# A change to a kernel

A Trainium2 kernel in raw Bass. Each change is traced through the code before it is run; then its result is given, and at the end why.

## The inputs

From the reference program:

~~~python
D_MODEL = 1024
BATCH = 1
SEQ = 256
DEPTH = 1
F32 = jnp.float32
EPS = 1e-6
PLE_DIM = 256
A_HEADS = 8
A_HEAD_DIM = 64
A_WIDTH = A_HEADS * A_HEAD_DIM
MOBA_BLOCK = 256
MOBA_TOPK = 3
MOBA_QCHUNK = 16
SSD_D_INNER = D_MODEL
SSD_HEAD_DIM = 64
SSD_HEADS = SSD_D_INNER // SSD_HEAD_DIM
SSD_GROUPS = 2
SSD_D_STATE = 128
SSD_CONV = 4
SSD_CHUNK = 256
SSD_CONV_DIM = SSD_D_INNER + 2 * SSD_GROUPS * SSD_D_STATE
MOE_GROUPS = 4
MOE_EXPERTS_PER_GROUP = 4
MOE_EXPERTS = MOE_GROUPS * MOE_EXPERTS_PER_GROUP
MOE_TOPK = 2
MOE_D_FF = 512
OFF_Q = 0
OFF_K = OFF_Q + A_WIDTH
OFF_V = OFF_K + A_WIDTH
OFF_Z = OFF_V + A_WIDTH
OFF_XBC = OFF_Z + SSD_D_INNER
OFF_DT = OFF_XBC + SSD_CONV_DIM
OFF_GA = OFF_DT + SSD_HEADS
OFF_GB = OFF_GA + D_MODEL
IN_DIM = OFF_GB + D_MODEL
HEAD_DIM = 64
QBLOCK = 128
EPS_2 = 1e-5
SWA_HEADS = 8
SWA_KV_HEADS = 2
SWA_WINDOW = 128
DIFF_HEADS = 4
NSA_HEADS = 8
NSA_KV_HEADS = 2
CMP_BLOCK = 32
CMP_STRIDE = 16
CMP_HIDDEN = 256
SEL_BLOCK = 64
SEL_TOPN = 16
def setup_inputs(seed=0):
    out = dict(first_inputs(seed))
    for name, value in second_inputs(seed + 1).items():
        if name != "x":
            out[name + "_2"] = value
    return out
def setup_inputs(seed=0):
    import zlib
    import numpy as np
    out = dict(_drawn_inputs(seed))
    spreads = {}
    factors = {'d_skip': 3.87,
     'ssd_norm_g': 2.725,
     'b_rg': 64.0,
     'b_re': 7.096,
     'b_in_2': 4.597,
     'sinks_2': 6.363,
     'diff_lambda_2': 5.271,
     'diff_subln_g_2': 2.838,
     'cmp_pos_2': 8.0,
     'cmp_b1_2': 40.077,
     'cmp_b2_2': 31.769,
     'router_b_2': 5.079,
     'exp_b1_2': 8.0,
     'exp_b2_2': 8.0,
     'ffn_norm_g': 3.987}
    for name, (base, spread) in spreads.items():
        noise = np.random.default_rng([zlib.crc32(name.encode()), seed]).standard_normal(out[name].shape)
        drawn = base * np.exp(spread * noise) if base else spread * noise
        out[name] = jnp.asarray(drawn.astype(out[name].dtype))
    for name, factor in factors.items():
        out[name] = (out[name] * factor).astype(out[name].dtype)
    return out
~~~

## The kernel

This version passes the check below. Parts that the changes do not touch are left out, as marked.

~~~python
from contextlib import ExitStack
import numpy as np
P = 128
T = 256
NT = T // P
D = 1024
KD = D // P
RING = 6
PASS = 4
SLOT = 4096
BIG = 1e30
R_BIG = 12484
# ... lines 13 to 16 left out
def build(nc, a):
# ... lines 18 to 24 left out
    W1, W2 = layouts()
    NE1, NE2 = 16, 32
    ctx = ExitStack()
    with ctx:
        sems = {}
        def sem(name):
            if name not in sems:
                sems[name] = ctx.enter_context(nc.semaphore(name))
            return sems[name]
# ... lines 34 to 37 left out
        XT = sb("x_T", KD * T).rearrange("p (k t) -> p k t", k=KD)
        r_mix = sb("r_mix", 2048)
        XN = r_mix.rearrange("p (t n) -> p t n", t=NT)
# ... lines 41 to 45 left out
        ident = sb("ident", P)
# ... lines 47 to 60 left out
        modT = sb("mod_T", 32)
        eps = sb("eps", 2)
        dtb, alog, dsk = sb("dt_bias_b", 16), sb("a_log_b", 16), sb("d_skip_b", 16)
# ... lines 64 to 67 left out
        cb2 = sb("cmp_b2_b", 64)
# ... lines 69 to 82 left out
        r_big = sb("r_big", R_BIG)
# ... lines 84 to 91 left out
        O1 = take(1024).rearrange("p (t n) -> p t n", t=2)
        silz = take(2048).rearrange("p (t n) -> p t n", t=2)
# ... lines 94 to 96 left out
        xs = r_big[:, 0:2048].rearrange("p (t n) -> p t n", t=2)
        xdt = XN
        Y = xbcP.rearrange("p c t -> p (c t)")[:, 0:2048].rearrange("p (t n) -> p t n", t=2)
        Mt = cvT.rearrange("p c t -> p (c t)").rearrange("p (b h n) -> p b h n", b=2, h=4)
        OT = r_big[:, 2048:3072].rearrange("p (c t) -> p c t", c=4)
        sg = r_big[:, 3072:4096].rearrange("p (t n) -> p t n", t=2)
        MRG1 = r_at.rearrange("p (t n) -> p t n", t=NT)
        AT1 = r_mix.rearrange("p (k t) -> p k t", k=KD)
# ... lines 105 to 117 left out
        HID = take(2048).rearrange("p (b n) -> p b n", b=2)
        GS = take(1024)
        SG = take(1024)
        US = take(1024)
# ... lines 122 to 124 left out
        HIDF = HID.rearrange("p b n -> p (b n)")
        HTF = HIDT.rearrange("p b n -> p (b n)")
        GSG = r_big[:, 7168:9216]
# ... lines 128 to 162 left out
        fill_bank = 512
        G12 = sb("mod_gates", 2048).rearrange("p (g n) -> p g n", g=2)
# ... lines 165 to 167 left out
        growA = G12[:, 0]
# ... lines 169 to 171 left out
        ps = [pairs[:, 1024 * i:1024 * i + 1024] for i in range(4)]
        def blk(w, r0, nk, c0, n):
            return w[r0:r0 + nk * P, c0:c0 + n].rearrange("(t p) n -> p t n", p=P)
        items, item_at = [], {}
        def item(name, w, r0, nk, c0, n):
            item_at[name] = len(items)
# ... lines 178 to 197 stand in the diff
            item(f"wo{h}", a["w_out"][0], 0, KD, 512 * h, 512)
        n_front1 = len(items)
        moe1_slot = n_front1 % RING
# ... lines 201 to 211 left out
        for nm, c0, n in (("qa", W2["qa"], 512), ("kva", W2["kva"], 256), ("qb", W2["qb"], 512), ("kb", W2["kb"], 512),
                          ("vb", W2["vb"], 512), ("qc", W2["qc"], 512), ("kvc", W2["kvc"], 256),
                          ("kvs", W2["kvc"] + 256, 256), ("kvw", W2["kvw"], 256)):
# ... lines 215 to 232 left out
        assert base_exp2 % RING == 0
        steps = {}
        seq = []
        def step(name, *names):
# ... lines 237 to 246 stand in the diff
        step("md10", "md4", "md5")
        step("nt0", "nt1", "qa", "ka", "va", "qb", "kb", "vb", "qc", "kc", "ksl", "vsl", "kwn", "vwn", "gn")
# ... lines 249 to 255 stand in the diff
        for i in range(12):
            last_step_of_item[f"mod{i}"] = f"md{i}"
        for b in range(3):
            last_step_of_item[f"wb{b}"] = f"y{b}1"
        for h in range(2):
            last_step_of_item[f"gm2{h}"] = f"g2{h}"
        def done_value(name):
            n = steps[name] + 1
            return n if steps[name] < n_s1 else n + 3 * n1_exp
        base_pd2 = len(seq) + 3 * n1_exp
        PD = sem("products_done")
        pair_free = [sem("pair0_free"), sem("pair1_free")]
        gate_free, up_free = sem("gate_psum_free"), sem("up_psum_free")
        slot_loaded = [sem(f"slot{i}_loaded") for i in range(RING)]
        def pair(name):
            return ps[steps[name] % 2]
# ... lines 272 to 281 left out
        n_att1 = len(chunks)
# ... lines 283 to 308 left out
        fill_total = len(fill_units) * N_FILL
# ... lines 310 to 319 stand in the diff
            return slopes(4)[h // 2] if kind == "diff" else slopes(8)[h]
# ... lines 321 to 325 left out
        ss_s = st[:, 36:52]
# ... lines 327 to 389 left out
        def _(sp):
            loads = {}
            def load(dst, src, s="vectors_loaded"):
                loads[s] = loads.get(s, 0) + 1
                sp.dma_start(dst, src).then_inc(sem(s), 16)
            def ring_load(j, ap, nk, n, wait):
                if wait is not None:
                    sp.wait_ge(PD, wait)
                s = j % RING
                dst = ring[:, s * SLOT:s * SLOT + nk * n].rearrange("p (t n) -> p t n", t=nk)
# ... lines 400 to 406 stand in the diff
                read_at.append(done_value(last_step_of_item[nm]) if nm in last_step_of_item else None)
# ... lines 408 to 442 left out
            starts = [(W2["qa"], 512), (W2["kva"], 256), (W2["qb"], 512), (W2["kb"], 512), (W2["vb"], 512),
                      (W2["qc"], 512), (W2["kvc"], 512), (W2["kvw"], 256), (W2["gn"], 24)] + \
# ... lines 445 to 450 stand in the diff
            wd = a["w_down"][0].rearrange("e f d -> (e f) d")
            def expert1(slot, kind, e, wait):
                w, nk, n = ((wg, KD, 512), (wu, KD, 512), (wd, 4, 1024))[kind]
                sp.wait_ge(PD, wait)
                src = w[bass.ds(e * (nk * P), nk * P), :].rearrange("(t p) n -> p t n", p=P)
                dst = ring[:, slot * SLOT:(slot + 1) * SLOT].rearrange("p (t n) -> p t n", t=nk)
                sp.dma_start(dst, src).then_inc(slot_loaded[slot], 16)
            j = n_front1
            def pair1(i, wait_of):
                for k in range(6):
                    expert1((j + k) % RING, k % 3, 2 * i + k // 3, wait_of(k))
            pair1(0, lambda k: read_at[j + k - RING])
# ... lines 463 to 469 stand in the diff
                     a["b_in_2"][0:1, c0:c0 + n], "p_loaded")
# ... lines 471 to 478 left out
            for k, (ap, nk, n) in enumerate(front2):
                last = base_mid + k - RING
                if last in filled_at:
                    sp.wait_ge(sem("fill_done"), filled_at[last])
# ... lines 483 to 487 left out
            def expert2(slot, part, e, wait):
                sp.wait_ge(PD, wait)
                if part < 4:
                    src, nk = w1e[bass.ds(e * D + 2 * P * part, 2 * P), :], 2
                else:
                    src, nk = w2e[bass.ds(e * D + 512 * (part - 4), 512), :], 4
                dst = ring[:, slot * SLOT:(slot + 1) * SLOT].rearrange("p (t n) -> p t n", t=nk)
                sp.dma_start(dst, src.rearrange("(t p) n -> p t n", p=P)).then_inc(slot_loaded[slot], 16)
            j = base_exp2
            b1e = a["exp_b1_2"][0].rearrange("e (q n) -> (e q) n", q=4)
            def pair2(i, wait_of, first=False):
                for k in range(12):
                    if k % 6 == 0 and not first:
                        sp.wait_ge(PD, wait_of(k))
                        sp.dma_start(b1q[0:97:32, k // 6], b1e[bass.ds(8 * i + 4 * (k // 6), 4), :])\
                            .then_inc(sem(f"b1_loaded{k // 6}"), 16)
                    expert2((j + k) % RING, k % 6, 2 * i + k // 6, wait_of(k))
# ... lines 505 to 507 left out
            for t in range(NT):
                sp.wait_ge(sem("out_ready"), t + 1)
                sp.dma_start(a["out"][0, P * t:P * t + P, :], X[:, t]).then_inc(sem("stored"), 16)
            sp.wait_ge(sem("stored"), 16 * NT)
        @block.gpsimd
        def _(pool):
            cnt = [0]
            def link(ins):
                cnt[0] += 1
                ins.then_inc(sem("pool_step"), 1)
                pool.wait_ge(sem("pool_step"), cnt[0])
# ... lines 519 to 546 left out
            for name in ("ht11", "no11"):
                pool.wait_ge(PD, done_value(name))
                g.memset(YS, 0.0).then_inc(sem("ys_cleared"), 1)
        @block.scalar
        def _(act):
            s = nc.scalar
            cnt = {}
            def link(ins, name="act_step"):
                cnt[name] = cnt.get(name, 0) + 1
                ins.then_inc(sem(name), 1)
                act.wait_ge(sem(name), cnt[name])
            def products(name):
                act.wait_ge(PD, done_value(name))
            def freed(ins, name):
                ins.then_inc(pair_free[steps[name] % 2], 1)
                act.wait_ge(pair_free[steps[name] % 2], steps[name] // 2 + 1)
            def square_sums(src, dst, nseg, width, scr):
                for t in range(NT):
                    for g in range(nseg):
                        link(s.activation(scr, src[:, t, g * width:(g + 1) * width], ACT.Square,
                                          accum_out=dst[:, t * nseg + g:t * nseg + g + 1]))
            def rms(src, eps_col, name, nseg=1, width=D, scr=None):
                square_sums(src, ss_s, nseg, width, scr)
# ... lines 570 to 575 stand in the diff
                    s.copy(gates2[b, h][:, t], ps[3][:, fill_bank:fill_bank + 512]).then_inc(sem("fill_copied"), 1)
            def attention(c0, c1):
                for c in range(c0, c1):
# ... lines 579 to 584 left out
                    for h in range(4):
                        ins = s.activation(SC[:, b, h, 0:nk], SC[:, b, h, 0:nk], ACT.Exp, bias=nm_s[:, b, h:h + 1],
                                           accum_out=rs_s[:, b, h:h + 1])
# ... lines 588 to 594 left out
                    s.copy(PT[0:rows, b, 0:4 * nt], ps[2][0:rows, 0:512 * nt]).then_inc(sem("probsT_ready"), 1)
# ... lines 596 to 610 left out
            freed(s.mul(qT, ps[steps["q"] % 2], 0.125), "q")
            products("k")
# ... lines 613 to 625 stand in the diff
            act.wait_ge(sem("dt_raw"), 1)
            dr, dabs, dtt, dA, ncs = [ssd_small[:, 32 * k:32 * k + 32] for k in range(5)]
            link(s.activation(dabs, dr, ACT.Abs))
# ... lines 629 to 643 stand in the diff
            def row_root(r, t, eps_col):
                for h in range(2):
                    c = 2 * t + h
                    act.wait_ge(sem(f"resid{r}_half"), c + 1)
                    link(s.activation(sq_rows[r], X[:, t, 512 * h:512 * h + 512], ACT.Square,
                                      accum_out=half_s[:, c:c + 1]))
                    if h == 0:
                        link(s.activation(root_bias[:, t:t + 1], half_s[:, c:c + 1], ACT.Identity, scale=1.0 / D,
                                          bias=eps[:, eps_col:eps_col + 1]))
                link(s.activation(half_s[:, c:c + 1], half_s[:, c:c + 1], ACT.Sqrt, scale=1.0 / D,
                                  bias=root_bias[:, t:t + 1]), f"root{r}_ready")
# ... lines 655 to 664 left out
            def rows_of(b, e):
                got = ps[b - 1].rearrange("p (k s) -> p k s", k=KD)
                def body(w):
                    n = min(w, P)
                    act.wait_ge(sem(f"gathered{b}"), e + 1)
                    s.copy(XG[:, :, 0:n], got[:, :, 0:n]).then_inc(sem(f"xg_ready{b}"), 1)
                return body
            def turned(b, half, e, w):
                act.wait_ge(sem(f"hidden_turned{b}"), b * e + (half + 1))
                s.copy(HIDT[:, half, 0:4 * w], ps[2 - b][:, 0:4 * w]).then_inc(sem(f"hiddenT_ready{b}"), 1)
# ... lines 675 to 688 left out
            def outputs_and_picks(b, e, w, pd_down):
                n = 512 if b == 1 and w == H2 else 1024
                if b == 1 or w != T:
                    act.wait_ge(PD, pd_down)
                    s.copy(YS[:, 0:n], ps[2][:, 0:n]).then_inc(sem(f"ys_ready{b}"), 1)
                act.wait_ge(sem(f"pick_turned{b}"), e + 1)
                s.copy(pickT, ps[1][:, 0:256] if b == 1 else ps[0][:, 512:768]).then_inc(sem(f"pickT_ready{b}"), 1)
            act.wait_ge(sem("gathered1"), 1)
            by_size(act, size_of(act, 0), rows_of(1, 0))
            with looped(act, 0, n1_exp) as e:
                size, size_next = size_of(act, e), size_of(act, e + 1)
                def body(w):
                    act.wait_ge(PD, 3 * e + (n_s1 + 1))
                    act.wait_ge(sem("sg_free"), e + 1)
                    s.activation(SG[:, 0:4 * w], ps[0][:, 0:4 * w], ACT.Silu).then_inc(gate_free, 1)
# ... lines 704 to 731 left out
            for nm, dst in (("ka", ka), ("ksl", ksl), ("kwn", kwn)):
                products(nm)
                src = pair(nm)[:, 0:256]
# ... lines 735 to 822 left out
        def _(dve):
            v = nc.vector
            cnt = {}
            def link(ins, name="dve_step"):
                cnt[name] = cnt.get(name, 0) + 1
                ins.then_inc(sem(name), 1)
                dve.wait_ge(sem(name), cnt[name])
# ... lines 830 to 832 left out
            def products(name):
                dve.wait_ge(PD, done_value(name))
            def freed(ins, name):
                ins.then_inc(pair_free[steps[name] % 2], 1)
                dve.wait_ge(pair_free[steps[name] % 2], steps[name] // 2 + 1)
            n_rms = [0]
            def scale_rows(dst, nseg=1, width=D, src=None):
                n_rms[0] += 1
                dve.wait_ge(sem("rms_ready"), n_rms[0])
                link(v.reciprocal(ss_s[:, 0:NT * nseg], ss_s[:, 0:NT * nseg]))
                for t in range(NT):
                    for g in range(nseg):
                        link(v.tensor_scalar(dst[:, t, g * width:(g + 1) * width], src[:, t, g * width:(g + 1) * width],
                                             ss_s[:, t * nseg + g:t * nseg + g + 1], None, ALU.mult))
# ... lines 847 to 887 left out
            def outputs(c):
# ... lines 889 to 903 left out
                src = ps[3][:, out_bank(c):out_bank(c) + 4 * w].rearrange("p (h n) -> p h n", h=4)
# ... lines 905 to 915 left out
                        link(v.tensor_tensor(out=dst, in0=t2[:, :, 0], in1=t2[:, :, 1], op=ALU.add), "outputs_scaled")
                    else:
                        dst = Oc[:, qt, 256 * hc:256 * hc + 256]
                        link(v.tensor_tensor(out=dst, in0=dst, in1=t4, op=ALU.add), "outputs_scaled")
            def attention(c0, c1):
                for c in range(c0, c1):
                    bias_scores(c)
                    if c > c0:
                        outputs(c - 1)
                outputs(c1 - 1)
# ... lines 926 to 929 left out
            dve.wait_ge(pair_free[0], 1)
# ... lines 931 to 933 left out
            def mod_added(n):
                i = mods_early[n]
                part, h = i // 2, i % 2
                c0 = 8 * (part if part < 2 else part - 1) + 4 * h
                products(f"md{i}")
                freed(v.tensor_tensor(out=modT[:, c0:c0 + 4], in0=pair(f"md{i}")[:, 0:4], in1=VT[:, 92 + c0:96 + c0],
                                      op=ALU.add), f"md{i}")
            def weighted_rows(j, acc, name):
                dve.wait_ge(slot_loaded[j % RING], uses_before(j))
# ... lines 943 to 947 left out
            def mod_sums(n):
                weighted_rows(item_at[f"mod{mods_early[n]}"], mod_sum[:, n % 2], "mod_summed")
# ... lines 950 to 962 stand in the diff
                        tap = VT[:, 44 + 12 * k + c:45 + 12 * k + c]
                        if k == 0:
                            ins = v.tensor_scalar(cvT[:, c], xbcP[:, c, 0:T], tap, VT[:, 32 + c:33 + c], ALU.mult, ALU.add)
                        else:
# ... lines 967 to 972 stand in the diff
            products("dt")
            freed(v.tensor_tensor(out=dr.rearrange("p (t h) -> p t h", t=2),
# ... lines 975 to 980 stand in the diff
            link(v.scalar_tensor_tensor(out=d3[0], in0=d3[1], scalar=-1.0,
# ... lines 982 to 988 stand in the diff
                products(f"xsT{k}")
                freed(v.tensor_copy(xs[:, :, 256 * k:256 * k + 256],
                                    pair(f"xsT{k}")[:, 0:512].rearrange("p (t n) -> p t n", t=2)), f"xsT{k}")
            link(v.tensor_tensor(out=xdt.rearrange("p t (h n) -> p t h n", n=64),
                                 in0=xs.rearrange("p t (h n) -> p t h n", n=64),
                                 in1=d3[1].unsqueeze(3).broadcast_to([P, 2, 16, 64]), op=ALU.mult), "xdt_ready")
            products("cs")
# ... lines 996 to 1003 stand in the diff
                if g >= 2:
                    dve.wait_ge(sem("ssd_heads_done"), g - 1)
                S4 = pair(f"cb{g}").rearrange("p (r j t) -> p j r t", r=2, j=2)
                for h in range(4):
                    hh = 4 * g + h
                    link(v.scalar_tensor_tensor(out=Mt[:, b, h, 0:256], in0=S4[:, h // 2, h % 2], scalar=ncs[:, hh:hh + 1],
                                                in1=MK[:, 0], op0=ALU.add, op1=ALU.add))
                    ins = v.scalar_tensor_tensor(out=Mt[:, b, h, 256:384], in0=S4[:, h // 2, h % 2, 128:256],
                                                 scalar=ncs[:, 16 + hh:17 + hh], in1=MK[:, 1, 128:256],
                                                 op0=ALU.add, op1=ALU.add)
                    if h < 3:
                        link(ins)
                freed(ins, f"cb{g}")
                flag("decay_biased")
            def times_g(g):
                b = g % 2
                gg = g // 2
                dve.wait_ge(sem("decay_exp"), g + 1)
                link(v.tensor_tensor(out=Mt[:, b, :, 0:256], in0=Mt[:, b, :, 0:256],
# ... lines 1023 to 1053 stand in the diff
                products(f"b{h}")
# ... lines 1055 to 1064 stand in the diff
                link(v.memset(comb0[:, :, 0:1], before_all))
                link(v.memset(sizes[0:1, :], 0))
# ... lines 1067 to 1272 left out
                ins = v.tensor_tensor(out=rows, in0=pair("c0")[64 + 32 * j:94 + 32 * j, 0:256], in1=rows, op=ALU.add)
# ... lines 1274 to 1438 left out
        def _(pe):
            mm = nc.tensor.matmul
            def begin(name):
                m = steps[name]
                if m >= 2:
                    pe.wait_ge(pair_free[m % 2], m // 2)
                return ps[m % 2]
            def slot_of(j, nk, n=None):
                n = n or SLOT // nk
                return ring[:, (j % RING) * SLOT:(j % RING) * SLOT + nk * n].rearrange("p (t n) -> p t n", t=nk)
            def slot(j, nk, n=None):
                pe.wait_ge(slot_loaded[j % RING], uses_before(j))
                return slot_of(j, nk, n)
            def all_free(name):
                for q in range(2):
                    pe.wait_ge(pair_free[q], (steps[name] - q) // 2 + 1)
            def lin_T(name, w, xT, nct, nk=KD, c0=0):
                out = begin(name).rearrange("p (c t) -> p c t", t=T)
                for ct in range(nct):
                    for k in range(nk):
                        ins = mm(out[:, ct], w[:, k, c0 + P * ct:c0 + P * ct + P], xT[:, k], start=(k == 0),
                                 stop=(k == nk - 1))
                ins.then_inc(PD, 1)
            def lin_N(name, w, xT, n, nk=KD, c0=0, bias=None):
                out = begin(name).rearrange("p (t n) -> p t n", t=NT)
                for t in range(NT):
                    for k in range(nk):
                        ins = mm(out[:, t, 0:n], xT[:, k, P * t:P * t + P], w[:, k, c0:c0 + n], start=(k == 0),
                                 stop=(k == nk - 1 and bias is None))
                    if bias is not None:
                        r, bc = bias
                        ins = mm(out[:, t, 0:n], ones[r:r + 1, 0:P], brow[r:r + 1, bc:bc + n], start=False, stop=True)
                ins.then_inc(PD, 1)
            def transposes(name, src, k0, n=4):
                out = begin(name).rearrange("p (c t) -> p c t", t=T)
                for k in range(n):
                    for t in range(NT):
                        ins = nc.tensor.transpose(out[:, k, P * t:P * t + P], src[:, t, P * (k0 + k):P * (k0 + k) + P],
                                                  ident)
                ins.then_inc(PD, 1)
            def turn_rows(r, t, src):
                pe.wait_ge(sem({"xt": "xn_ready", "nt": "xn2_ready"}.get(r) or f"rows_normed{r}"), t + 1)
                o = begin(f"{r}{t}" if r in ("xt", "nt") else f"ht{r}{t}")
                for k in range(KD):
                    ins = nc.tensor.transpose(o[:, P * k:P * k + P], src[:, t, P * k:P * k + P], ident)
                ins.then_inc(PD, 1)
# ... lines 1485 to 1499 stand in the diff
                    if k < KD:
                        mm(o, XT[:, k, P * t:P * t + P], w[:, k], start=(k == 0), stop=False)
# ... lines 1502 to 1505 left out
            def attention(c0, c1):
# ... lines 1507 to 1517 left out
                for c in range(c0, c1):
# ... lines 1519 to 1528 left out
                    for m in range(4 * nt):
                        h, kt = m // nt, m % nt
                        ins = nc.tensor.transpose(ps[2][0:rows, P * m:P * m + P],
                                                  SC[:, c % 2, h, P * kt:P * kt + rows], ident)
# ... lines 1533 to 1542 stand in the diff
                                     PT[0:rows, c % 2, h * nt + kt], map_values(kind, 4 * hc + h, kt),
                                     start=(kt == 0), stop=(kt == nt - 1))
# ... lines 1545 to 1550 left out
            nc.tensor.transpose(ps[0][:, P:P + 40], vr[0:40, P:2 * P], ident[0:40, 0:40]).then_inc(PD, 1)
# ... lines 1552 to 1555 left out
            I = item_at
            def mod_T(n):
                o = begin(f"md{mods_early[n]}")
                pe.wait_ge(sem("mod_summed"), n + 1)
                for ct in range(4):
                    ins = mm(o[:, ct:ct + 1], mod_sum[:, n % 2, P * ct:P * ct + P], ones[:, 0:1], start=True, stop=True)
                ins.then_inc(PD, 1)
            lin_T("q", slot(I["q"], KD), XT, 4)
            lin_T("k", slot(I["k"], KD), XT, 4)
# ... lines 1565 to 1581 stand in the diff
                for s_ in range(2):
                    ins = mm(o[:, g, s_], cvT[:, 8 + g, P * s_:P * s_ + P], cvT[:, 10 + g], start=True, stop=True)
# ... lines 1584 to 1601 left out
            def cum_rows(g):
                o = begin(f"cb{g}")
                for h in range(4):
                    r, row = 64 * (h % 2), 64 * (h % 2) + 2 * g + h // 2
                    ins = mm(o[:, score_col(h):score_col(h) + T], ident[r:r + 8, row:row + 1].broadcast_to([8, P]),
                             cum_T[r:r + 8], start=True, stop=True)
                ins.then_inc(PD, 1)
            def ssd_heads(g):
                pe.wait_ge(sem("decay_ready"), g + 1)
                for h in range(4):
                    hh = 4 * g + h
                    c = slice(64 * hh, 64 * hh + 64)
                    m = Mt[:, g % 2, h]
                    mm(ps[2][:, c], m[:, 0:P], xdt[:, 0, c], start=True, stop=True)
# ... lines 1616 to 1643 stand in the diff
            for h in range(2):
                pe.wait_ge(pair_free[steps[f"mt{h}"] % 2], steps[f"mt{h}"] // 2 + 1)
# ... lines 1646 to 1678 left out
            def ranks(n, step_name, turn):
# ... lines 1680 to 1683 left out
                mm(o[:, n:2 * n], tri[:, 1, P:T], sel[:, 1, 0:n], start=True, stop=True).then_inc(PD, 1)
# ... lines 1685 to 1688 left out
            def half_up(j, load_value, dst, size):
                pe.wait_ge(slot_loaded[j % RING], load_value)
# ... lines 1691 to 1705 left out
            def turn_hidden(size):
                src = HID[:, 0]
# ... lines 1708 to 1712 left out
            def half_down(j, load_value, size):
                pe.wait_ge(slot_loaded[j % RING], load_value)
                w_ = ring[:, (j % RING) * SLOT:(j % RING + 1) * SLOT].rearrange("p (t n) -> p t n", t=4)
                def body(w):
                    for f in range(4):
                        beg, end = f == 0, f == 3
                        for h in range(2):
                            cols = w_[:, f, 512 * h:512 * h + 512]
                            if w == H2:
                                at = P * (f % 2) + H2 * (f // 2)
# ... lines 1723 to 2049 left out
            def gate(b, h):
                lin_N(f"g{b}{h}", slot(J[f"gm{b}{h}"], KD), XT, 512, bias=seg(9 + 2 * b + h))
# ... lines 2052 to 2106 left out
~~~

## The check

Each version is built for the chip and then run in the instruction-level simulator with its race detector on. The run must end, and the outputs must be finite and agree with the reference within bounds. A version can fail by a data race, a semaphore race, a deadlock, NaN or inf, wrong values, a read of memory that it has not written, or a refusal by the build. The simulator fills memory that was never written with NaN and refuses most reads of bytes that still belong to an earlier tile.

## Change 1, to the kernel above

~~~diff
--- before.py
+++ after.py
@@ -178,20 +178,29 @@
             items.append((blk(w, r0, nk, c0, n), nk, n))
         w_in, w_in2 = a["w_in"][0], a["w_in_2"][0]
         mods_early, mods_late = (0, 1, 2, 3, 6, 7, 8, 9), (10, 4, 5)
-        for m, (nm, c0) in zip(mods_early[0:6], (("k", W1["k"]), ("v", W1["v"]), ("z0", W1["z"]), ("z1", W1["z"] + 512),
-                                                 ("x0", W1["xbc"]), ("x1", W1["xbc"] + 512))):
-            if nm == "k":
-                item("q", w_in, 0, KD, W1["q"], 512)
-            item(nm, w_in, 0, KD, c0, 512)
+        def mod_item(m):
             item(f"mod{m}", a["mod_w_2"][0], 0, KD, 512 * m, 512)
+        item("q", w_in, 0, KD, W1["q"], 512)
+        item("k", w_in, 0, KD, W1["k"], 512)
+        mod_item(0)
+        item("v", w_in, 0, KD, W1["v"], 512)
+        mod_item(1)
+        for h in range(2):
+            item(f"z{h}", w_in, 0, KD, W1["z"] + 512 * h, 512)
+        item("x0", w_in, 0, KD, W1["xbc"], 512)
+        mod_item(2)
+        mod_item(3)
+        item("x1", w_in, 0, KD, W1["xbc"] + 512, 512)
+        mod_item(6)
         item("x2", w_in, 0, KD, W1["xbc"] + 1024, 512)
+        mod_item(7)
         item("ga0", w_in, 0, KD, W1["ga"], 512)
         item("ga1", w_in, 0, KD, W1["ga"] + 512, 512)
         item("gb0", w_in, 0, KD, W1["gb"], 512)
         item("gb1", w_in, 0, KD, W1["gb"] + 512, 512)
         item("woa", a["w_out_a"][0], 0, 4, 0, 1024)
         for m in mods_early[6:8]:
-            item(f"mod{m}", a["mod_w_2"][0], 0, KD, 512 * m, 512)
+            mod_item(m)
         for h in range(2):
             item(f"wob{h}", a["w_out_b"][0], 0, KD, 512 * h, 512)
         for h in range(2):
@@ -237,10 +246,10 @@
             for nm in (name,) + names:
                 steps[nm] = len(seq)
                 seq.append(nm)
-        step("vec", "xt0", "xt1", "q", "k", "md0", "v", "md1", "z0", "md2", "z1", "md3", "x0", "md6",
-             "x1", "md7", "x2", "dt")
-        step("G", "xsT0", "xsT1", "xsT2", "xsT3", "cs", "ot1", "cb0", "ga0", "cb1", "ga1", "cb2", "gb0", "cb3", "gb1")
-        step("a0", "a1", "yt0", "yt1", "b0", "md8", "md9", "b1")
+        step("vec", "xt0", "xt1", "q", "k", "md0", "v", "md1")
+        step("x0", "ot1", "md2", "x1", "md3", "x2", "dt", "md6", "ga0", "md7")
+        step("G", "xsT0", "xsT1", "xsT2", "xsT3", "cs", "cb0", "ga1", "cb1", "gb0", "cb2", "gb1", "cb3")
+        step("a0", "a1", "yt0", "b0", "b1", "md8", "md9")
         step("mt0", "mt1", "wo00", "wo01", "wo10", "ht10", "wo11", "rp10", "rt10", "ht11", "rp11", "rt11", "rk1")
         n_s1 = len(seq)
         step("ptr", "p0", "p1", "pg0", "pp0", "pg1", "pp1")
@@ -249,7 +258,7 @@
         step("c0", "md11", "cT", "cc")
         step("bt0", "g20", "bt2", "y00", "y01", "g21", "bt1", "y20", "y21", "y10", "y11")
         step("nt2", "nt3", "no00", "no01", "no10", "ht20", "no11", "rp20", "rt20", "ht21", "rp21", "rt21", "rk2")
-        last_step_of_item = dict(q="q", k="k", v="v", z0="z0", z1="z1", x0="x0", x1="x1", x2="x2", woa="a1", ga0="ga0",
+        last_step_of_item = dict(q="q", k="k", v="v", x0="x0", x1="x1", x2="x2", woa="a1", ga0="ga0",
                                  ga1="ga1", wob0="b0", gb0="gb0", wob1="b1", gb1="gb1", wo0="wo10", wo1="wo11",
                                  pg0="pg0", pg1="pg1", pp="pp1", qa="qa", kva="va", qb="qb", kb="kb", vb="vb",
                                  qc="qc", kvc="kc", kvs="vsl", kvw="vwn", cw0="c0", cw1="c0", w2o0="no10", w2o1="no11")
@@ -310,10 +319,15 @@
         def fill_range(c, part):
             at = 4 * (c - n_att1 - 1) + 2 * part
             return range(max(at, 0), min(max(at + 2, 0), fill_total))
+        fill1_units = [(h, t) for h in range(2) for t in range(NT)]
+        fill1_total = len(fill1_units) * KD
+        def fill1_range(c, part):
+            at = KD * c + 5 * part
+            return range(at, at + (3 if part else 5))
         def units_done(c, part):
             return [n // N_FILL for n in fill_range(c, part) if n % N_FILL == N_FILL - 1]
         def out_bank(c):
-            return 512 * (c % 2) if c < n_att1 else 0
+            return 0
         def score_col(h):
             return 512 * (h % 2) + 256 * (h // 2)
         def map_slope(kind, h):
@@ -400,7 +414,7 @@
                 sp.dma_start(dst, ap).then_inc(slot_loaded[s], 16)
             read_at = []
             for nm, idx in item_at.items():
-                read_at.append(done_value(last_step_of_item[nm]))
+                read_at.append(done_value(last_step_of_item[nm]) if nm in last_step_of_item else None)
             for k in range(3 * n1_exp):
                 read_at.append(n_s1 + k + 1)
             for nm, idx in after1.items():
@@ -445,6 +459,8 @@
                      [(W2["gm"] + 512 * i, 512) for i in range(6)]
             for j in range(RING, n_front1):
                 ap, nk, n = front1[j]
+                if read_at[j - RING] is None:
+                    sp.wait_ge(sem("fill1_done"), 2 * (j - RING - item_at["z0"]) + 2)
                 ring_load(j, ap, nk, n, read_at[j - RING])
             wg = a["w_gate"][0].rearrange("e d f -> (e d) f")
             wu = a["w_up"][0].rearrange("e d f -> (e d) f")
@@ -463,7 +479,7 @@
             with looped(sp, 1, n1_exp // 2) as i:
                 pair1(i, lambda k: 6 * i + (n_s1 + k - RING + 1))
             assert j + 3 * n1_exp == base_mid
-            sp.wait_ge(sem("ssd_gated"), 1)
+            sp.wait_ge(sem("ssd_gated"), 2)
             sp.wait_ge(sem("h1_ready"), NT)
             for s, (c0, n) in enumerate(starts):
                 load(brow[32 * (s % 4):32 * (s % 4) + 1, 512 * (s // 4):512 * (s // 4) + n],
@@ -570,6 +586,14 @@
                 link(s.activation(ss_s[:, 0:NT * nseg], ss_s[:, 0:NT * nseg], ACT.Sqrt, bias=eps[:, eps_col:eps_col + 1],
                                   scale=1.0 / width), name)
             def fill_copied(c, part):
+                if c < n_att1:
+                    for n in fill1_range(c, part):
+                        if n % KD == KD - 1:
+                            h, t = fill1_units[n // KD]
+                            act.wait_ge(sem("fill1_done"), n // KD + 1)
+                            s.copy(silz[:, t, 512 * h:512 * h + 512], ps[3][:, fill_bank:fill_bank + 512])\
+                                .then_inc(sem("fill1_copied"), 1)
+                    return
                 for u in units_done(c, part):
                     b, h, t = fill_units[u]
                     act.wait_ge(sem("fill_done"), u + 1)
@@ -613,13 +637,12 @@
             freed(s.copy(kT, pair("k")), "k")
             products("v")
             freed(s.copy(v1, pair("v")), "v")
-            for h in range(2):
-                products(f"z{h}")
-                freed(s.activation(silz[:, :, 512 * h:512 * h + 512], pair(f"z{h}").rearrange("p (t n) -> p t n", t=2),
-                                   ACT.Silu), f"z{h}")
+            attention(0, n_att1)
             for h in range(3):
                 products(f"x{h}")
                 freed(s.copy(xbcP[:, 4 * h:4 * h + 4, 3:259], pair(f"x{h}").rearrange("p (c t) -> p c t", c=4)), f"x{h}")
+            act.wait_ge(sem("fill1_copied"), len(fill1_units))
+            link(s.activation(silz, silz, ACT.Silu))
             act.wait_ge(sem("conv_done"), 1)
             link(s.activation(cvT, cvT, ACT.Silu), "conv_ready")
             act.wait_ge(sem("small_loaded"), 16 * n_small)
@@ -629,15 +652,24 @@
             link(s.activation(dabs, dabs, ACT.Exp, scale=-1.0))
             link(s.activation(dA[:, 0:16], alog, ACT.Exp))
             link(s.activation(dabs, dabs, ACT.Ln, bias=ones[:, 0:1]), "dt_logs")
-            attention(0, n_att1)
             gates = (("ga0", MRG1[:, :, 0:512]), ("ga1", MRG1[:, :, 512:1024]), ("gb0", gateB[0]), ("gb1", gateB[1]))
-            for g, (name, dst) in enumerate(gates):
+            def gate_out(g):
+                name, dst = gates[g]
+                products(name)
+                freed(s.activation(dst, pair(name), ACT.Sigmoid), name)
+            gate_out(0)
+            for g in range(4):
                 act.wait_ge(sem("decay_biased"), g + 1)
                 s.activation(Mt[:, g % 2], Mt[:, g % 2], ACT.Exp).then_inc(sem("decay_exp"), 1)
-                products(name)
-                freed(s.activation(dst, pair(name), ACT.Sigmoid), name)
-            act.wait_ge(sem("ssd_gated"), 1)
-            rms(Y, 0, "rms_ready", nseg=2, width=512, scr=XN[:, 0, 0:512])
+                if g < 3:
+                    gate_out(g + 1)
+            for gr in range(2):
+                act.wait_ge(sem("ssd_gated"), gr + 1)
+                for t in range(NT):
+                    link(s.activation(r_big[:, 0:512], Y[:, t, 512 * gr:512 * gr + 512], ACT.Square,
+                                      accum_out=ss_s[:, 2 * gr + t:2 * gr + t + 1]))
+                link(s.activation(ss_s[:, 2 * gr:2 * gr + 2], ss_s[:, 2 * gr:2 * gr + 2], ACT.Sqrt, bias=eps[:, 0:1],
+                                  scale=1.0 / 512), "y_root")
             for t in range(2):
                 products(f"mt{t}")
                 freed(s.copy(AT1[:, 4 * t:4 * t + 4], pair(f"mt{t}")), f"mt{t}")
@@ -950,13 +982,7 @@
             def mod_scale(c0, g0):
                 link(v.scalar_tensor_tensor(out=modT[:, c0:c0 + 8], in0=modT[:, c0:c0 + 8], scalar=1.0,
                                             in1=VT[:, g0:g0 + 8], op0=ALU.add, op1=ALU.mult))
-            for n in range(6):
-                mod_sums(n)
-                if n:
-                    mod_added(n - 1)
-            mod_added(5)
-            mod_scale(8, 16)
-            for h in range(3):
+            def conv(h):
                 dve.wait_ge(pair_free[steps[f"x{h}"] % 2], steps[f"x{h}"] // 2 + 1)
                 for k in range(4):
                     for c in range(4 * h, 4 * h + 4):
@@ -967,6 +993,22 @@
                             ins = v.scalar_tensor_tensor(out=cvT[:, c], in0=xbcP[:, c, k:k + T], scalar=tap,
                                                          in1=cvT[:, c], op0=ALU.mult, op1=ALU.add)
                     link(ins)
+            mod_sums(0)
+            mod_sums(1)
+            mod_added(0)
+            mod_added(1)
+            attention(0, n_att1)
+            mod_sums(2)
+            products("ot1")
+            freed(v.tensor_copy(OT, pair("ot1")), "ot1")
+            mod_sums(3)
+            mod_added(2)
+            conv(0)
+            mod_sums(4)
+            conv(1)
+            mod_added(3)
+            mod_sums(5)
+            conv(2)
             flag("conv_done")
             dve.wait_ge(sem("small_loaded"), 16 * n_small)
             dr, dabs, dtt, dA, ncs = [ssd_small[:, 32 * k:32 * k + 32] for k in range(5)]
@@ -975,6 +1017,9 @@
                                   in0=pair("dt").rearrange("p (t n) -> p t n", t=2)[:, :, 0:16],
                                   in1=dtb.unsqueeze(1).broadcast_to([P, 2, 16]), op=ALU.add), "dt")
             flag("dt_raw")
+            mod_added(4)
+            mod_added(5)
+            mod_scale(8, 16)
             dve.wait_ge(sem("dt_logs"), 1)
             link(v.scalar_tensor_tensor(out=dtt, in0=dr, scalar=0.0, in1=dabs, op0=ALU.max, op1=ALU.add))
             d3 = [x.rearrange("p (t h) -> p t h", t=2) for x in (dr, dtt, ncs)]
@@ -982,7 +1027,6 @@
                                         in1=dA[:, 0:16].unsqueeze(1).broadcast_to([P, 2, 16]),
                                         op0=ALU.mult, op1=ALU.mult), "da_ready")
             link(v.tensor_scalar(nsnk, snk, -1.0, None, ALU.mult))
-            attention(0, n_att1)
             products("G")
             freed(v.tensor_copy(GT, pair("G").rearrange("p (g s t) -> p g s t", g=2, s=2)), "G")
             for k in range(4):
@@ -996,8 +1040,6 @@
             link(v.tensor_scalar(ncs, pair("cs")[:, 0:32], -1.0, None, ALU.mult))
             link(v.tensor_copy(cum_T[0:8], pair("cs")[0:8, 512:768]))
             freed(v.tensor_copy(cum_T[64:72], pair("cs")[64:72, 512:768]), "cs")
-            products("ot1")
-            freed(v.tensor_copy(OT, pair("ot1")), "ot1")
             def decay(g):
                 b = g % 2
                 products(f"cb{g}")
@@ -1023,31 +1065,47 @@
                                      in1=GT[:, gg, 0:1].broadcast_to([P, 4, 256]), op=ALU.mult))
                 link(v.tensor_tensor(out=Mt[:, b, :, 256:384], in0=Mt[:, b, :, 256:384],
                                      in1=GT[:, gg, 1:2, 128:256].broadcast_to([P, 4, 128]), op=ALU.mult), "decay_ready")
-            for g in range(4):
-                decay(g)
-                if g:
-                    times_g(g - 1)
-            times_g(3)
-            dve.wait_ge(sem("ssd_heads_done"), 4)
-            link(v.tensor_tensor(out=Y.rearrange("p t (h n) -> p t h n", n=64),
-                                 in0=xs.rearrange("p t (h n) -> p t h n", n=64),
-                                 in1=dsk.unsqueeze(1).unsqueeze(3).broadcast_to([P, 2, 16, 64]), op=ALU.mult))
-            for t in range(2):
-                link(v.tensor_tensor(out=Y[:, t], in0=Y[:, t], in1=ps[2 + t], op=ALU.add))
-            link(v.tensor_tensor(out=Y, in0=Y, in1=silz, op=ALU.mult), "ssd_gated")
             def halves(dst, h):
                 return dst[:, :, 512 * h:512 * h + 512]
             def two(name):
                 return pair(name).rearrange("p (t n) -> p t n", t=2)
-            for h in range(2):
+            def y_gated(gr):
+                dve.wait_ge(sem("ssd_heads_done"), 2 * gr + 2)
+                c = slice(512 * gr, 512 * gr + 512)
+                for t in range(NT):
+                    link(v.tensor_tensor(out=Y[:, t, c], in0=Y[:, t, c], in1=ps[2 + t][:, c], op=ALU.add))
+                link(v.tensor_tensor(out=halves(Y, gr), in0=halves(Y, gr), in1=halves(silz, gr), op=ALU.mult), "ssd_gated")
+            def y_normed(gr):
+                dve.wait_ge(sem("y_root"), gr + 1)
+                roots = ss_s[:, 2 * gr:2 * gr + 2]
+                link(v.reciprocal(roots, roots))
+                c = slice(512 * gr, 512 * gr + 512)
+                for t in range(NT):
+                    ins = v.scalar_tensor_tensor(out=Y[:, t, c], in0=Y[:, t, c], scalar=roots[:, t:t + 1], in1=growA[:, c],
+                                                 op0=ALU.mult, op1=ALU.mult)
+                link(ins, "y_ready")
+            def attention_gated(h):
                 products(f"a{h}")
                 dve.wait_ge(pair_free[steps[f"ga{h}"] % 2], steps[f"ga{h}"] // 2 + 1)
                 freed(v.tensor_tensor(out=halves(MRG1, h), in0=two(f"a{h}"), in1=halves(MRG1, h), op=ALU.mult), f"a{h}")
-            scale_rows(Y, nseg=2, width=512, src=Y)
-            link(v.tensor_tensor(out=Y, in0=Y, in1=growA.unsqueeze(1).broadcast_to([P, 2, D]), op=ALU.mult), "y_ready")
-            for h in range(2):
-                products(f"yt{h}")
-                freed(v.tensor_copy(AT1[:, 4 * h:4 * h + 4], pair(f"yt{h}")), f"yt{h}")
+            decay(0)
+            link(v.tensor_tensor(out=Y.rearrange("p t (h n) -> p t h n", n=64),
+                                 in0=xs.rearrange("p t (h n) -> p t h n", n=64),
+                                 in1=dsk.unsqueeze(1).unsqueeze(3).broadcast_to([P, 2, 16, 64]), op=ALU.mult))
+            for g in range(1, 4):
+                decay(g)
+                times_g(g - 1)
+            y_gated(0)
+            times_g(3)
+            attention_gated(0)
+            y_normed(0)
+            attention_gated(1)
+            products("yt0")
+            freed(v.tensor_copy(AT1[:, 0:4], pair("yt0")), "yt0")
+            y_gated(1)
+            y_normed(1)
+            dve.wait_ge(sem("y_turned"), 1)
+            link(v.tensor_copy(AT1[:, 4:8], ps[2]), "yT_ready")
             mod_sums(6)
             mod_sums(7)
             for h in range(2):
@@ -1055,10 +1113,9 @@
                 dve.wait_ge(pair_free[steps[f"gb{h}"] % 2], steps[f"gb{h}"] // 2 + 1)
                 freed(v.tensor_tensor(out=gateB[h], in0=two(f"b{h}"), in1=gateB[h], op=ALU.mult), f"b{h}")
                 link(v.tensor_tensor(out=halves(MRG1, h), in0=halves(MRG1, h), in1=gateB[h], op=ALU.add), "merged")
-                if h == 0:
-                    mod_added(6)
-                    mod_added(7)
-                    mod_scale(24, 24)
+            mod_added(6)
+            mod_added(7)
+            mod_scale(24, 24)
             def routing_ahead(n, before_all):
                 link(v.memset(rank[:, :, 32:33], -1.0))
                 link(v.memset(rank[:, :, n:n + 1], -1.0))
@@ -1485,15 +1542,25 @@
             def seg(s_, off=0):
                 return 32 * (s_ % 4), 512 * (s_ // 4) + off
             def fill(c, part):
+                if c < n_att1:
+                    for n in fill1_range(c, part):
+                        u, k = n // KD, n % KD
+                        h, t = fill1_units[u]
+                        w = slot(item_at[f"z{h}"], KD) if k == 0 else slot_of(item_at[f"z{h}"], KD)
+                        if k == 0 and u:
+                            pe.wait_ge(sem("fill1_copied"), u)
+                        ins = mm(ps[3][:, fill_bank:fill_bank + 512], XT[:, k, P * t:P * t + P], w[:, k], start=(k == 0),
+                                 stop=(k == KD - 1))
+                        if k == KD - 1:
+                            ins.then_inc(sem("fill1_done"), 1)
+                    return
                 for n in fill_range(c, part):
                     u, k = n // N_FILL, n % N_FILL
                     b, h, t = fill_units[u]
                     o = ps[3][:, fill_bank:fill_bank + 512]
                     if k == 0:
                         w = slot(base_mid + after1[f"gm{b}{h}"], KD)
-                        if u == 0:
-                            pe.wait_ge(sem("outputs_scaled"), n_att1)
-                        else:
+                        if u:
                             pe.wait_ge(sem("fill_copied"), u)
                     else:
                         w = slot_of(base_mid + after1[f"gm{b}{h}"], KD)
@@ -1533,10 +1600,8 @@
                     ins.then_inc(sem("probs_transposed"), 1)
                     fill(c, 1)
                     pe.wait_ge(sem("probsT_ready"), c + 1)
-                    if c > n_att1:
+                    if c:
                         pe.wait_ge(sem("outputs_scaled"), c)
-                    elif c >= 2:
-                        pe.wait_ge(sem("outputs_scaled"), c - 1)
                     for h in range(4):
                         for kt in range(nt):
                             ins = mm(ps[3][:, out_bank(c) + w * h:out_bank(c) + w * h + w],
@@ -1565,17 +1630,20 @@
             mod_T(0)
             lin_N("v", slot(I["v"], KD), XT, 512)
             mod_T(1)
-            for h in range(2):
-                lin_N(f"z{h}", slot(I[f"z{h}"], KD), XT, 512)
-                mod_T(2 + h)
-            for h in range(3):
-                lin_T(f"x{h}", slot(I[f"x{h}"], KD), XT, 4)
-                if h < 2:
-                    mod_T(4 + h)
+            all_free("md1")
+            attention(0, n_att1)
+            lin_T("x0", slot(I["x0"], KD), XT, 4)
+            pe.wait_ge(sem("outputs_scaled"), n_att1)
+            transposes("ot1", O1, 0)
+            mod_T(2)
+            lin_T("x1", slot(I["x1"], KD), XT, 4)
+            mod_T(3)
+            lin_T("x2", slot(I["x2"], KD), XT, 4)
             pe.wait_ge(sem("small_loaded"), 16 * n_small)
             lin_N("dt", wdt, XT, 16)
-            all_free("dt")
-            attention(0, n_att1)
+            mod_T(4)
+            lin_N("ga0", slot(I["ga0"], KD), XT, 512)
+            mod_T(5)
             pe.wait_ge(sem("conv_ready"), 1)
             o = begin("G").rearrange("p (g s t) -> p g s t", g=2, s=2)
             for g in range(2):
@@ -1616,28 +1684,52 @@
                     mm(ps[3][:, c], m[:, P:T], xdt[:, 0, c], start=True, stop=False)
                     ins = mm(ps[3][:, c], m[:, T:T + P], xdt[:, 1, c], start=False, stop=True)
                 ins.then_inc(sem("ssd_heads_done"), 1)
-            pe.wait_ge(sem("outputs_scaled"), n_att1)
-            transposes("ot1", O1, 0)
-            for g, name in enumerate(("ga0", "ga1", "gb0", "gb1")):
-                cum_rows(g)
+            def gate(name):
                 lin_N(name, slot(I[name], KD), XT, 512)
-                if g == 1:
-                    pe.wait_ge(sem("xdt_ready"), 1)
-                if g:
-                    ssd_heads(g - 1)
+            def attention_out(h):
+                lin_N(f"a{h}", slot(I["woa"], 4), OT, 512, nk=4, c0=512 * h)
+            def half_of_b(h, half):
+                if half == 0:
+                    o = begin(f"b{h}").rearrange("p (t n) -> p t n", t=NT)
+                else:
+                    o = pair(f"b{h}").rearrange("p (t n) -> p t n", t=NT)
+                w = slot(I[f"wob{h}"], KD)
+                for t in range(NT):
+                    for k in range(4 * half, 4 * half + 4):
+                        ins = mm(o[:, t], AT1[:, k, P * t:P * t + P], w[:, k], start=(k == 0), stop=(k == KD - 1))
+                if half:
+                    ins.then_inc(PD, 1)
+            pe.wait_ge(pair_free[steps["cs"] % 2], steps["cs"] // 2 + 1)
+            cum_rows(0)
+            gate("ga1")
+            cum_rows(1)
+            gate("gb0")
+            pe.wait_ge(sem("xdt_ready"), 1)
+            ssd_heads(0)
+            cum_rows(2)
+            gate("gb1")
+            ssd_heads(1)
+            cum_rows(3)
+            attention_out(0)
+            ssd_heads(2)
+            attention_out(1)
             ssd_heads(3)
-            for h in range(2):
-                lin_N(f"a{h}", slot(I["woa"], 4), OT, 512, nk=4, c0=512 * h)
             pe.wait_ge(sem("y_ready"), 1)
             transposes("yt0", Y, 0)
-            transposes("yt1", Y, 4)
             pe.wait_ge(pair_free[steps["yt0"] % 2], steps["yt0"] // 2 + 1)
-            pe.wait_ge(pair_free[steps["yt1"] % 2], steps["yt1"] // 2 + 1)
-            for h in range(2):
-                lin_N(f"b{h}", slot(I[f"wob{h}"], KD), AT1, 512)
-                if h == 0:
-                    mod_T(6)
-                    mod_T(7)
+            half_of_b(0, 0)
+            half_of_b(1, 0)
+            pe.wait_ge(sem("y_ready"), 2)
+            for k in range(4):
+                for t in range(NT):
+                    ins = nc.tensor.transpose(ps[2][:, T * k + P * t:T * k + P * t + P],
+                                              Y[:, t, 512 + P * k:512 + P * k + P], ident)
+            ins.then_inc(sem("y_turned"), 1)
+            pe.wait_ge(sem("yT_ready"), 1)
+            half_of_b(0, 1)
+            half_of_b(1, 1)
+            mod_T(6)
+            mod_T(7)
             pe.wait_ge(sem("merged"), 2)
             for h in range(2):
                 transposes(f"mt{h}", MRG1, 4 * h)
~~~

### Trace

1. The diff, in order.
 - Items: `q,k,mod0,v,mod1,z0,z1,x0,mod2,mod3,x1,mod6,x2,mod7,ga0,...` replace the alternating order; ring slots move.
 - Steps: `z0,z1,yt1` go; `ot1`, `ga0`, `md6`, `md7`, `md8`, `md9` move.
 - `last_step_of_item` loses `z0,z1`; `read_at` may be None.
 - `fill1_units/range`; `out_bank` becomes 0.
 - SP waits `fill1_done`; `ssd_gated` wait becomes 2.
 - ACT: z copies from `ps[3]` bank 7 into `silz`; attention earlier; gates re-spaced; `y_root` replaces one `rms`, with scratch `r_big[:, 0:512]`.
 - DVE: attention earlier, `conv(h)`, Y in two halves, `yT_ready`.
 - PE: `fill` for z, `outputs_scaled` waits, `half_of_b`, transposes into `ps[2]`.

2. Items. Numbering: q0 k1 mod0 2 v3 mod1 4 z0 5 z1 6 x0 7 mod2 8 mod3 9 x1 10 mod6 11 x2 12 mod7 13 ga0 14 ga1 15 gb0 16 gb1 17 woa 18 mod8 19 mod9 20 wob0 21 wob1 22 wo0 23 wo1 24. The total is 25, as before, so `moe1_slot` and the `base_exp2 % RING` assert see no shift from this.

3. Steps. vec0 xt0 1 xt1 2 q3 k4 md0 5 v6 md1 7 x0 8 ot1 9 md2 10 x1 11 md3 12 x2 13 dt14 md6 15 ga0 16 md7 17 G18 xsT 19-22 cs23 cb0 24 ga1 25 cb1 26 gb0 27 cb2 28 gb1 29 cb3 30 a0 31 a1 32 yt0 33 b0 34 b1 35 md8 36 md9 37 mt0 38. `n_s1` falls from 54 to 51, so every later step swaps pair. Printed users go through `pair(name)`, `begin`, `done_value` and `n_s1`, so they follow. Some expert code names `ps[0]` and `ps[1]` outright; its hand-over lines are left out, and nothing printed shows a clash there.

4. Can the ring loads lock up? Loads j=6..10 wait for q, k, md0, v, md1, all before attention. j=11 (mod6) has `read_at[5]` None and waits `fill1_done` 2*(11-6-5)+2 = 2; j=12 (x2) waits 4. z0 sits in slot 5 from the first round, z1 (j=6) follows q, so the fills need nothing later. j=13 waits x0, 14 md2, 15 md3, 16 x1, 17 md6, 18 x2, 19 md7, 20 ga0, 21 ga1, 22 gb0, 23 gb1, 24 a1. On PE, ga0 (step 16) needs only load 14, that is md2 (step 10); gb1 (step 29) needs md6 (15); woa (a0, step 31) needs x2. Each load depends on an earlier step than its user. Closed.

5. The z fill. `fill1_range`: c=0 gives 0..4 then 5..7; c=2 gives 16..20, 21..23; c=3 gives 24..28, 29..31. Four units of 8 need four chunks; 8 heads, four per chunk, two query tiles agree with that. Unit u starts after `fill1_copied` >= u, which ACT raises after `fill1_done` >= u, raised at the end of chunk u-1's part 1. PE issues `fill(c, 1)` before waiting for `probsT_ready`, so ACT may copy before or after its PT copy without a cycle. The calls of `fill_copied` themselves are left out.

6. Bank clash in `ps[3]`? Outputs now stay in cols 0:512 and the fill in 512:1024: separate 2 KiB banks. The Trainium skill's PSUM page says `first_mm` clears bits only in its own bank, so the interleaved z group survives. Reusing one output bank needs DVE finished: `if c: pe.wait_ge(sem("outputs_scaled"), c)` holds that. DVE does `bias_scores(c)` and then `outputs(c-1)`, and PE has issued scores for c already; no cycle.

7. Attention moved forward. `all_free("md1")` waits 4 on both pairs; steps 0..7 are freed before, md0 and md1 by `mod_added(0)`, `mod_added(1)` ahead of DVE's attention. `nsnk` is now written afterwards, but `sinks_2` belongs to the second block and is still written before that. The `small_loaded` waits now follow the first attention; which inputs that covers is partly left out, while the named ones (`dtb`, `alog`, `wdt`) are used after the wait.

8. The middle section. `OT` is written after `ot1`, which PE issues after every attention product, so v-type data at `r_big[:, 2048:3072]` is past use. `mod_sum[:, n % 2]`: n=2 follows md0, n=3 md1, n=4 `mod_added(2)`, n=5 `mod_added(3)`. pair_free: md2 (10) wants pair0 >= 5, x0 freed by ACT; x1 (11) wants pair1 >= 5, ot1; md3 wants md2; x2 wants x1; dt wants md3; md6 wants x2; ga0 wants dt; md7 wants md6; G wants ga0, freed after `dt_logs`. DVE reaches each release in that order. `silz` is Silu'd after `fill1_copied` 4 and before `conv_ready`; DVE's later `dt_logs` wait orders its read.

9. The state-space loop. cb1 wants cb0 freed by `decay(0)`; gb0 wants ga1, released after exp 0; gb1 wants gb0, after exp 1; a0 wants gb1, after exp 2; a1 wants cb3. `decay(3)` waits `ssd_heads_done` 2, and PE's heads 1 needs only `times_g(1)`, issued earlier. Heads 3 needs `times_g(3)`, behind `y_gated(0)`, which wants count 2 only. No cycle. The wait on cs's release guards `cum_T`.

10. Does `y_gated(0)` collide with heads 2 and 3? Groups 0 and 1 are heads 0..7, cols 0:512, banks 4 and 6. Later heads write cols 512:1024, banks 5 and 7. Bank 7's last z copy precedes `conv_ready`, on which PE waited. Each tensor_tensor takes one PSUM input.

11. Y halves. The early Y multiply overwrites `xbcP` after all convs on DVE, and xs is read there, before ACT's scratch at `r_big[:, 0:512]`, which waits `ssd_gated` 1. `ss_s` columns 0:2 and 2:4 are disjoint, matching `roots`. In `y_normed` only the second write carries the increment; VectorE is strict FIFO by the skill's TensorE page, and the two writes touch different rows of Y. ACT's squares finish before `y_root`, so the in-place write cannot overtake them. `rms_ready` loses one use on both sides.

12. `AT1[:, 0:4]` lies over `xdt[:, 0]`. The copy waits for PD of yt0, which PE issues after heads 3; the skill's TensorE page says matmuls complete in program order, so xdt has been read.

13. `half_of_b`: b0 in pair 0 waits a1, b1 in pair 1 waits yt0. Both groups stay open with `start` only at k=0, one bank per t, and nothing else writes `ps[0]` or `ps[1]` between. The transposes into `ps[2]` follow `y_ready` 2, after DVE's read of it; layout T*k+P*t equals that of `transposes`. `yT_ready` guards cols 4:8. PD order is b0, b1, md8, md9, matching the step list; md8 wants b0 freed, md9 b1, both in the DVE loop before `mod_added(6)`.

14. `gate(name)` is rebound by the later `gate(b, h)`; its printed uses finish first.

15. Weighing: no printed line yields a fault. The riskiest new access is the copy into `AT1[:, 0:4]` over xdt, closed by `products("yt0")` behind heads 3. The residue is the pair swap in left-out expert code and the earlier attention. The forecast is a pass.

Verdict before the run: it passes the check (chance of passing: 77 in 100).

### Result

The version passed the check. It also gave the right result on a Trainium2 chip.

## Why change 1 passed

A near version failed with a data race:

~~~text
RaceCondition: Single-core race (core 0)
WRITE(mod_gates) without proper synchronization with prior op READ(mod_gates) which is PE instruction #384, but this WRITE is only synchronized with PE instructions through #381.
Prior Instruction I-3822 :  PE Matmult out=[dt.float32@pairs_set+256:[[4096, 128], [1, 256]]] in=[dt.float32@mod_gates_set+1024:[[2048, 8], [1, 256]], dt.float32@ident_set+1:[[128, 8], [0, 128]]] start_tensor_calc=True stop_tensor_calc=True tile_size=(32, 128) tile_position=(0, 0) 
[cut]
~~~

From that version to this one:

~~~diff
--- before.py
+++ after.py
@@ -667,5 +667,5 @@
                 act.wait_ge(sem("ssd_gated"), gr + 1)
                 for t in range(NT):
-                    link(s.activation(XN[:, 0, 0:512], Y[:, t, 512 * gr:512 * gr + 512], ACT.Square,
+                    link(s.activation(r_big[:, 0:512], Y[:, t, 512 * gr:512 * gr + 512], ACT.Square,
                                       accum_out=ss_s[:, 2 * gr + t:2 * gr + t + 1]))
                 link(s.activation(ss_s[:, 2 * gr:2 * gr + 2], ss_s[:, 2 * gr:2 * gr + 2], ACT.Sqrt, bias=eps[:, 0:1],
@@ -1700,4 +1700,5 @@
                 if half:
                     ins.then_inc(PD, 1)
+            pe.wait_ge(pair_free[steps["cs"] % 2], steps["cs"] // 2 + 1)
             cum_rows(0)
             gate("ga1")
~~~

The weak place that the message shows is `cum_rows(0)`. It reads `cum_T`, which VectorE fills from the `cs` product. The old order had `ot1` between `cs` (23) and `cb0` (25); both used pair 1, so `begin("cb0")` itself waited for the release of `cs`. The change moves `ot1` away. Now `cb0` is step 24, on pair 0, and `begin` waits only for 12 releases there, the last being `xsT3`. The added `pe.wait_ge(pair_free[steps["cs"] % 2], steps["cs"] // 2 + 1)` asks pair 1 for its 12th release, which `freed(v.tensor_copy(cum_T[64:72], ...), "cs")` gives after both copies.

The near version lacks that line. Its message names PE #384: 8 partitions of `mod_gates` at column 1024, `ident_set+1`, output at column 256. That fits `cum_rows(0)` at h = 2, where row is 1 and `score_col` is 256. The write is not named; it is likely the copy into `cum_T[0:8]`, ordered after PE only by `products("cs")`, which fits "through #381". The definition of `cum_T` is left out.

The rule comes from the code: `begin` waits only on releases of its own pair, so a later release on the other pair is not covered.

The trace in hindsight. The forecast was right. Step 9 holds the deciding point in one sentence, "The wait on cs's release guards `cum_T`", without saying that `begin("cb0")` had covered it until `ot1` moved and the pairs parted. Step 15 names the `AT1[:, 0:4]` copy as riskiest; its closing line is sound, but the near run broke at `cum_T`. Step 5 (chunk count), step 6 (scores already issued), step 7 (`nsnk`, `small_loaded`), step 8 (what lies under `OT`) and step 3 (expert pairs) rested on left-out lines or inference; the pass settles those doubts for this version.

To carry over. When a step is moved out of a sequence that alternates between two PSUM pairs, recount the parity of its neighbours: a wait on a reused pair may also have been the only order between a VectorE copy to SBUF and the matmul that reads it.
